# A change to a kernel

A Trainium2 kernel in Tile. Each change is traced through the code before it is run; then its result is given, and at the end why.

## The inputs

From the reference program:

~~~python
D_MODEL = 1024
BATCH = 1
SEQ = 512
DEPTH = 1
DEC_BATCH = 8
DEC_SEQ = 4
PAST_LEN = 4096
PAGE_SIZE = 128
N_RET_HEADS = 4
RET_HEAD_DIM = 256
D_RET = N_RET_HEADS * RET_HEAD_DIM
CHUNK = 128
D_CONV = D_MODEL
CONV_WIDTH = 31
N_MEM = 256
N_XA_HEADS = 4
XA_HEAD_DIM = 256
D_XA = N_XA_HEADS * XA_HEAD_DIM
N_BRANCH = 3
D_FF = 4 * D_MODEL
ROPE_BASE = 10000.0
EPS = 1e-6
D_IN = 4 * D_RET + 2 * D_CONV + D_XA + N_BRANCH * D_MODEL
SPLITS = (D_RET, 2 * D_RET, 3 * D_RET, 4 * D_RET, 4 * D_RET + 2 * D_CONV, 4 * D_RET + 2 * D_CONV + D_XA)
kernel_name = "gated_retention_conformer_memory_decoder_step"
_first_inputs = setup_inputs
_narrow_inputs = setup_inputs
~~~

The reference program's inputs, by name, type and shape:

~~~text
x_prompt: float32 [1, 512, 1024]
x_sample: float32 [8, 4, 1024]
mem_prompt: float32 [1, 256, 1024]
state_ret: float32 [1, 8, 4, 256, 256]
state_conv: float32 [1, 8, 30, 1024]
cache_mem_k: float32 [1, 8, 256, 4, 256]
cache_mem_v: float32 [1, 8, 256, 4, 256]
g_mix: float32 [1, 1024]
w_in: float32 [1, 1024, 10240]
ret_gn_g: float32 [1, 1024]
conv_w: float32 [1, 31, 1024]
conv_b: float32 [1, 1024]
conv_ln_g: float32 [1, 1024]
conv_ln_b: float32 [1, 1024]
w_conv_out: float32 [1, 1024, 1024]
w_out: float32 [1, 1024, 1024]
g_ffn: float32 [1, 1024]
w_up: float32 [1, 1024, 4096]
w_down: float32 [1, 4096, 1024]
g_mem: float32 [1, 1024]
w_mem_kv: float32 [1, 1024, 2048]
g_final: float32 [1024]
~~~

## The kernel

This version passes the check below. Parts that the changes do not touch are left out, as marked.

~~~python
from contextlib import ExitStack
import numpy as np
import concourse.bacc as bacc
import concourse.bass as bass
import concourse.tile as tile
from concourse import mybir
from concourse.bass_utils import run_bass_kernel_spmd
from concourse.masks import make_identity
F32 = mybir.dt.float32
F32R = mybir.dt.float32r
AF = mybir.ActivationFunctionType
ALU = mybir.AluOpType
AX = mybir.AxisListType
P = 128
D = 1024
NC8 = 8
SEQ = 512
NB = 8
NS = 4
TS = NB * NS
T = SEQ + TS
HALF = T // 2
NH = 4
NM = 256
CW = 31
EXT = CW - 1
XS = EXT + NS
NFF = 32
EPS = 1e-6
SCALE = 1.0 / 16.0
TAIL = EXT + NB * XS
SC_OFF = (0, 512, 896, 1152)
SC_W = 1280
VEC = {n: 8 * i for i, n in enumerate(
    ["g_mix", "gn", "conv_b", "ln_g", "ln_b", "g_ffn", "g_mem", "g_final"])}
NVEC = 64 + 8 * CW
C_KDEC = 0
C_GQ = 16
C_PAR = 20
C_G4 = 22
NCC = 26
GLU_AT = [2, 4, 12, 19, 25, 31, 37, 43]
NT = 7
PE_NS = dict(xa1=4500, xa2=1100, xa3=4500, xa4=220, ret_k=1100, ret_scores=3200, ret_intra_s=850, ret_v=1100,
             ret_o=5600, ret_state=2600, ret_back=1100, ret_upd=900)
def _free(ap):
    n = 1
    for s in ap.shape[1:]:
        n *= s
    return n
class Builder:
    def __init__(self, ctx, tc, a, o):
        self.tc, self.nc, self.a, self.o = tc, tc.nc, a, o
        self.sb = ctx.enter_context(tc.tile_pool(name="sb", bufs=1))
        self.ps = ctx.enter_context(tc.tile_pool(name="ps", bufs=1, space=bass.MemoryType.PSUM))
        self.posts = {}
        self.loaded = {}
        self.taps = []
        self.dve_ns = 0.0
        self.pe_ns = 0.0
        self.uid = 0
    def name(self, s):
        self.uid += 1
        return f"{s}_{self.uid}"
    def big(self, s, shape, dt=F32):
        return self.sb.tile(shape, dt, name=self.name(s), tag="B", bufs=7)
    def tmp(self, s, n=T, dt=F32):
        return self.sb.tile([P, n], dt, name=self.name(s), tag="T", bufs=NT)
    def small(self, s, dt=F32):
        return self.sb.tile([P, 2 * P], dt, name=self.name(s), tag="U", bufs=3)
    def const(self, s, shape, dt=F32):
        return self.sb.tile(shape, dt, name=s, tag=s)
    def bank(self, s):
        return self.ps.tile([P, 512], F32, name=self.name(s), tag="ax", bufs=4)
    def v(self, fn, out, *args, **kw):
        n = _free(out)
        self.dve_ns += 75 + n * {"tensor_scalar": 0.55, "reciprocal": 6.3}.get(fn, 1.05)
        return getattr(self.nc.vector, fn)(out, *args, **kw)
    def tt(self, out, x, y, op):
        self.v("tensor_tensor", out, x, y, op=op)
    def stt(self, out, x, s, y, op0, op1):
        self.v("scalar_tensor_tensor", out, x, s, y, op0=op0, op1=op1)
    def act(self, out, x, f, **kw):
        self.nc.scalar.activation(out, x, f, **kw)
    def split(self, hi, lo, src):
        self.nc.scalar.copy(hi, src)
        yield
        self.tt(lo, src, hi, ALU.subtract)
    def run(self, jobs, end=None):
        gens = []
        for j in jobs:
            g = j()
            if g is not None:
                gens.append(g)
        while gens:
            for g in list(gens):
                try:
                    next(g)
                except StopIteration:
                    gens.remove(g)
            if len(gens) == 1 and end is not None and self.taps and self.dve_ns < end:
                self.taps.pop(0)[1]()
    def mm3(self, out, wh, wl, xh, xl, start, stop):
        mm = self.nc.tensor.matmul
        mm(out, wh, xh, start=start, stop=False)
        mm(out, wh, xl, start=False, stop=False)
        mm(out, wl, xh, start=False, stop=stop)
    def vec(self, n, j):
        return self.vecs[:, VEC[n] + j: VEC[n] + j + 1]
    def post(self, t, fn, ns=0):
        self.posts.setdefault(t, []).append((fn, ns))
    @staticmethod
    def two(ap):
        return ap.rearrange("p (a b) -> p a b", a=2)
    def load(self, t):
        if t >= len(self.chunks) or "parts" in self.chunks[t]:
            return
        w, idx = self.chunks[t]["w"]
        self.loaded[t] = []
        for s in self.chunks[t]["ks"]:
            raw = self.sb.tile([P, 4, P], F32, name=self.name("raw"), tag="raw", bufs=4)
            self.nc.sync.dma_start(out=raw, in_=self.a[w][idx][:, 4 * s:4 * s + 4])
            self.loaded[t].append(raw)
    def prep(self, t):
        if t >= len(self.chunks) or "parts" in self.chunks[t]:
            return
        parts = []
        raws = self.loaded.pop(t)
        for raw in raws:
            hi = self.sb.tile([P, 4, P], F32R, name=self.name("whi"), tag="whi", bufs=4)
            lo = self.sb.tile([P, 4, P], F32R, name=self.name("wlo"), tag="wlo", bufs=4)
            self.nc.scalar.copy(hi, raw)
            parts.append((hi, lo))
        self.chunks[t]["parts"] = lambda: parts
        for raw, (hi, lo) in zip(raws, parts):
            yield
            self.tt(lo, raw, hi, ALU.subtract)
    def pe_cost(self, t):
        c = self.chunks[t]
        return len(c["hs"]) * len(c["ks"]) * 12 * (115 if c["n"] > 256 else 109)
    def step(self, t):
        c = self.chunks[t]
        mm = self.nc.tensor.matmul
        pt = self.ps.tile([P, 2, 512], F32, name=self.name("pp"), tag="pp", bufs=2)
        parts = c["parts"]()
        xh, xl = c["rhs"]()
        n, nk = c["n"], 4 * len(c["ks"])
        for k in range(nk):
            wh, wl = parts[k // 4][0][:, k % 4], parts[k // 4][1][:, k % 4]
            for w, x in ((wh, xh), (wh, xl), (wl, xh)):
                for s in c["hs"]:
                    mm(pt[:, s, :n], w, x[:, 4 * c["ks"][0] + k, s * n:(s + 1) * n],
                       start=(k == 0 and w is wh and x is xh),
                       stop=(k == nk - 1 and w is wl))
        self.pe_ns += self.pe_cost(t)
        self.dve_ns = max(self.dve_ns, self.pe_ns)
        posts = self.posts.pop(t, [])
        tails = [f() for f, _ in posts]
        self.pe_ns += sum(ns for _, ns in posts)
        end = self.pe_ns + self.pe_cost(t + 1) if t + 1 < len(self.chunks) else 0
        jobs = [lambda: c["evac"](pt), lambda: self.prep(t + 2)]
        tails = [f for f in tails if f is not None]
        if sum(ns for _, ns in posts) > 1500:
            self.run(jobs, end)
            self.run(tails, end)
        else:
            self.run(jobs + tails, end)
        self.load(t + 4)
        while self.taps and self.dve_ns < end:
            self.taps.pop(0)[1]()
    def flush(self, c):
        while self.taps and self.taps[0][0] <= c:
            self.taps.pop(0)[1]()
    def evac_mem(self, j):
        def f(pt):
            t = self.tmp("mkv", NM)
            self.nc.scalar.copy(t, pt[:, 0, :NM])
            self.store(self.o["mkv"][j], t)
            if j < 8:
                yield from self.split(self.mk[:, 0, j], self.mk[:, 1, j], pt[:, 0, :NM])
            else:
                self.post(self.index[("mem", j)] + 1, lambda: self.mv_transpose(j - 8, t), 250)
        return f
    def mv_transpose(self, j, t):
        b = self.bank("mvt")
        for nb in range(2):
            self.nc.tensor.transpose(b[:, nb * P:(nb + 1) * P], t[:, nb * P:(nb + 1) * P], self.ident)
        sl = slice(j * P, (j + 1) * P)
        return lambda: self.split(self.mv[:, 0, :, sl], self.mv[:, 1, :, sl], self.two(b[:, :2 * P]))
    def evac_qx(self, h, c):
        def f(pt):
            if h == 0 and c == 0:
                xw = self.big("xw", [P, 4 * T + 4 * SEQ], F32R)
                self.qx = xw[:, :4 * T].rearrange("p (s c t) -> p s c t", s=2, c=2)
                self.pT = xw[:, 4 * T:].rearrange("p (s c t) -> p s c t", s=2, c=2)
            src = pt[:, :, :HALF]
            self.sparse_q(c, pt[:, 1, HALF - TS:HALF])
            yield from self.split(self.two(self.qx[:, 0, c]), self.two(self.qx[:, 1, c]), src)
        return f
    def sparse_q(self, c, src, eng=None):
        s = src.rearrange("p (g w i) -> p g w i", w=2, i=NS)
        d = self.qsp[:, c].rearrange("p w (g r) -> p w g r", r=32)
        for w in range(2):
            self.nc.scalar.copy(d[:, w, :, NS * w:NS * w + NS], s[:, :, w])
    @staticmethod
    def valid(ap):
        return ap.rearrange("p (g r) -> p g r", r=32)[:, :, :2 * NS]
    @staticmethod
    def pack8(ap):
        return ap.rearrange("p (g r) -> p g r", r=2 * NS)
    def load_s8(self, src, key):
        t = self.sb.tile([P, 4, 2, 256], F32, name=self.name("s8"), tag="S8", bufs=2)
        self.nc.sync.dma_start(out=t, in_=src)
        self.s8[key] = t
    def xa1(self, h):
        sc = [self.bank("xs") for _ in range(3)]
        mm = self.nc.tensor.matmul
        for lb in range(4):
            out = sc[lb // 2][:, (lb % 2) * NM:(lb % 2) * NM + NM]
            for c in range(2):
                q = [self.qx[:, s, c, lb * P:(lb + 1) * P] for s in range(2)]
                k = [self.mk[:, s, 2 * h + c] for s in range(2)]
                self.mm3(out, q[0], q[1], k[0], k[1], c == 0, c == 1)
        for w in range(2):
            for c in range(2):
                for g in range(4):
                    mm(sc[2][32 * g:32 * g + 32, :NM], self.qsp[:, c, w, 32 * g:32 * g + 32],
                       self.s8[("k", w)][:, g, c], start=(w == 0 and c == 0), stop=(w == 1 and c == 1),
                       skip_group_check=True)
        def tail():
            for w in range(2):
                self.load_s8(self.a["cmv"][h, w], ("v", w))
            mx = self.sb.tile([P, 6], F32, name=self.name("mx"), tag="mx", bufs=1)
            nm = self.sb.tile([P, 6], F32, name=self.name("nm"), tag="nm", bufs=1)
            sm = self.sb.tile([P, 6], F32, name=self.name("sm"), tag="sm", bufs=1)
            rs = self.sb.tile([P, 6], F32, name=self.name("rs"), tag="rs", bufs=1)
            self.dve_ns += 1400
            for b in range(2):
                self.nc.vector.reduce_max(mx[:, 2 * b:2 * b + 2], self.two(sc[b]), axis=AX.X)
            self.nc.vector.reduce_max(mx[:, 4:5], sc[2][:, :NM], axis=AX.X)
            self.v("tensor_scalar", nm[:, :5], mx[:, :5], -SCALE, None, op0=ALU.mult)
            p4 = self.sb.tile([P, 4, NM], F32, name=self.name("p"), tag="P5")
            ps = self.sb.tile([P, NM], F32, name=self.name("psm"), tag="OS")
            self.p = [p4[:, i] for i in range(4)] + [ps]
            for lb in range(5):
                self.act(self.p[lb], sc[lb // 2][:, (lb % 2) * NM:(lb % 2) * NM + NM], AF.Exp,
                         bias=nm[:, lb:lb + 1], scale=SCALE, accum_out=sm[:, lb:lb + 1])
            yield
            yield
            yield
            self.v("reciprocal", rs[:, :5], sm[:, :5])
            for lb in range(5):
                self.act(self.p[lb], self.p[lb], AF.Copy, scale=rs[:, lb:lb + 1])
        return tail
    def xa2(self, h):
        tp = [self.bank("xt") for _ in range(3)]
        for nb in range(2):
            for lb in range(4):
                self.nc.tensor.transpose(tp[nb][:, lb * P:(lb + 1) * P], self.p[lb][:, nb * P:(nb + 1) * P],
                                         self.ident)
        for nb in range(2):
            self.nc.tensor.transpose(tp[2][:, nb * P:(nb + 1) * P], self.p[4][:, nb * P:(nb + 1) * P], self.ident)
        def tail():
            for nb in range(2):
                self.nc.scalar.copy(self.pT[:, 0, nb], tp[nb])
            for nb in range(2):
                yield
                self.tt(self.pT[:, 1, nb], tp[nb], self.pT[:, 0, nb], ALU.subtract)
            for nb in range(2):
                s = tp[2][:, nb * P:(nb + 1) * P].rearrange("p (g r) -> p g r", r=32)
                d = self.pm[:, nb].rearrange("p w (g r) -> p w g r", r=32)
                for w in range(2):
                    self.nc.scalar.copy(d[:, w, :, NS * w:NS * w + NS], s[:, :, NS * w:NS * w + NS])
        return tail
    def xa3(self, h):
        ob = [self.bank("xo") for _ in range(3)]
        mm = self.nc.tensor.matmul
        for c in range(2):
            for nb in range(2):
                sl = slice(h * 256 + c * P, h * 256 + (c + 1) * P)
                self.mm3(ob[c], self.mv[:, 0, nb, sl], self.mv[:, 1, nb, sl],
                         self.pT[:, 0, nb], self.pT[:, 1, nb], nb == 0, nb == 1)
        for w in range(2):
            for nb in range(2):
                for g in range(4):
                    mm(ob[2][32 * g:32 * g + 32, :256], self.pm[:, nb, w, 32 * g:32 * g + 32],
                       self.s8[("v", w)][:, g, nb], start=(w == 0 and nb == 0), stop=(w == 1 and nb == 1),
                       skip_group_check=True)
        def tail():
            for w in range(2):
                if h < 3:
                    self.load_s8(self.a["cmk"][h + 1, w], ("k", w))
                else:
                    self.load_s8(self.a["st"][0, w], ("s", w))
            for c in range(2):
                self.nc.scalar.copy(self.m[:, 2 * h + c, :SEQ], ob[c])
            self.os = self.sb.tile([P, 256], F32, name=self.name("os"), tag="OS")
            self.nc.scalar.copy(self.os, ob[2][:, :256])
        return tail
    def xa4(self, h):
        b = self.sample_back()
        def tail():
            for c in range(2):
                self.nc.scalar.copy(self.pack8(self.m[:, 2 * h + c, SEQ:]), self.valid(b[:, c * P:(c + 1) * P]))
        return tail
    def sample_back(self):
        b = self.bank("sb")
        for c in range(2):
            self.nc.tensor.transpose(b[:, c * P:(c + 1) * P], self.os[:, c * P:(c + 1) * P], self.ident)
        return b
    def evac_gate2(self, j):
        def f(pt):
            s = self.tmp("sg")
            self.act(self.two(s), pt[:, :, :HALF], AF.Sigmoid)
            yield
            self.tt(self.m[:, j], self.m[:, j], s, ALU.mult)
        return f
    def evac_a(self, c):
        def f(pt):
            self.abuf = self.tmp("a")
            self.nc.scalar.copy(self.two(self.abuf), pt[:, :, :HALF])
        return f
    def evac_gt(self, c):
        def f(pt):
            s = self.tmp("gt")
            self.act(self.two(s), pt[:, :, :HALF], AF.Sigmoid)
            if c >= 2:
                self.flush(c - 2)
            e = self.sb.tile([P, EXT + SEQ + NB * XS], F32, name=self.name("ext"), tag="ext", bufs=2)
            self.nc.vector.memset(e[:, :EXT], 0.0)
            es = e[:, EXT + SEQ:].rearrange("p (b x) -> p b x", x=XS)
            self.nc.sync.dma_start(out=e[:, EXT + SEQ:], in_=self.a["sconv"][:, c])
            yield
            self.tt(e[:, EXT:EXT + SEQ], self.abuf[:, :SEQ], s[:, :SEQ], ALU.mult)
            self.tt(es[:, :, EXT:], self.abuf[:, SEQ:].rearrange("p (b x) -> p b x", x=NS),
                    s[:, SEQ:].rearrange("p (b x) -> p b x", x=NS), ALU.mult)
            self.store(self.o["cs"][c], e[:, SEQ:])
            self.queue_conv(c, e, es)
        return f
    def queue_conv(self, c, e, es):
# ... lines 341 to 345 left out
        def tap(w):
            d = odd if w % 2 else y
            self.stt(d, e[:, w:w + SEQ], self.vecs[:, w0 + w:w0 + w + 1], d, ALU.mult, ALU.add)
        def join():
            self.tt(y, y, odd, ALU.add)
        def sample():
            cwb = self.vecs[:, w0:w0 + CW].unsqueeze(1).to_broadcast([P, NB, CW])
            r = self.sb.tile([P, NS, NB], F32, name=self.name("cr"), tag="cr", bufs=1)
            for i in range(0, NS, 2):
                pr = self.tmp("pr", 2 * NB * CW).rearrange("p (i b w) -> p i b w", i=2, b=NB)
                for d in range(2):
                    self.tt(pr[:, d], es[:, :, i + d:i + d + CW], cwb, ALU.mult)
                self.dve_ns += 580
                self.nc.vector.reduce_sum(r[:, i:i + 2], pr, axis=AX.X)
            self.v("tensor_scalar", self.y[:, c, SEQ:].rearrange("p (b i) -> p i b", i=NS), r,
                   self.vec("conv_b", c), None, op0=ALU.add)
        def total():
            if c == 0:
                self.ysum = self.sb.tile([P, T], F32, name="ysum", tag="ysum")
                self.v("tensor_copy", self.ysum, self.y[:, 0])
            else:
                self.tt(self.ysum, self.ysum, self.y[:, c], ALU.add)
        for w in range(2, CW):
            self.taps.append((c, lambda w=w: tap(w)))
        self.taps.append((c, sample))
        self.taps.append((c, join))
        self.taps.append((c, total))
    def evac_rope(self, which, h, c):
        def f(pt):
            src = pt[:, :, :HALF]
            cos, sin = self.two(self.cs[:, 0]), self.two(self.cs[:, 1])
            if c == 0:
                if which == "k":
                    self.kq = self.big("kq", [P, 2, 4, T], F32R)
                self.t1, self.t2 = self.tmp("t1"), self.tmp("t2")
                self.tt(self.two(self.t1), src, cos, ALU.mult)
                self.tt(self.two(self.t2), src, sin, ALU.mult)
                return
            t3, t4 = self.tmp("t3"), self.tmp("t4")
            self.tt(self.two(t3), src, sin, ALU.mult)
            self.tt(self.two(t4), src, cos, ALU.mult)
            self.tt(self.t1, self.t1, t3, ALU.subtract)
            self.tt(t4, t4, self.t2, ALU.add)
            base = 0 if which == "k" else 2
            full = (self.t1, t4)
            for d in range(2):
                self.nc.scalar.copy(self.kq[:, 0, base + d], full[d])
                if which == "q":
                    self.sparse_q(d, full[d][:, SEQ:])
            for d in range(2):
                yield
                self.tt(self.kq[:, 1, base + d], full[d], self.kq[:, 0, base + d], ALU.subtract)
            if which == "k":
                self.kf = full
                yield from self.stack_k([x[:, SEQ:] for x in full])
        return f
    def evac_v(self, h, c):
        def f(pt):
            t = self.tmp("vf")
            self.nc.scalar.copy(self.two(t), pt[:, :, :HALF])
            self.vf[c] = t
            if c == 0:
                self.vcat = self.small("vcat", F32R).rearrange("p (c s) -> p c s", c=2)
            lo = self.spread(self.vcat[:, c], t[:, SEQ:])
            yield
            self.tt(lo[:, :, 1], t[:, SEQ:].rearrange("p (b i) -> p b i", i=NS), lo[:, :, 0], ALU.subtract)
        return f
    def spread(self, dst, src):
        d = dst.rearrange("p (b w i) -> p b w i", w=4, i=NS)
        s = src.rearrange("p (b i) -> p b i", i=NS)
        self.nc.scalar.copy(d, s.unsqueeze(2).to_broadcast([P, NB, 4, NS]))
        return d
    def stack_k(self, src):
        self.kdup = self.small("kdup").rearrange("p (c s) -> p c s", c=2)
        self.kcat = self.small("kcat", F32R).rearrange("p (c s) -> p c s", c=2)
        t = self.sb.tile([P, 2, TS], F32, name=self.name("ks"), tag="ks", bufs=1)
        for c in range(2):
            self.tt(t[:, c], src[c], self.dec[:, SEQ + P:], ALU.mult)
        lo = [self.spread(self.kcat[:, c], t[:, c]) for c in range(2)]
        for c in range(2):
            self.spread(self.kdup[:, c], src[c])
        yield
        for c in range(2):
            self.tt(lo[c][:, :, 2], t[:, c].rearrange("p (b i) -> p b i", i=NS), lo[c][:, :, 0], ALU.subtract)
    def evac_g(self, c):
        def f(pt):
            s = self.tmp("sgm")
            self.act(self.two(s), pt[:, :, :HALF], AF.Sigmoid)
            yield
            self.w[c] = self.tmp("w")
            self.tt(self.two(self.w[c]), pt[:, :, :HALF], self.two(s), ALU.mult)
        return f
    def evac_gate0(self, c):
        def f(pt):
            s = self.tmp("sgm")
            self.act(self.two(s), pt[:, :, :HALF], AF.Sigmoid)
            yield
            self.tt(self.w[c], self.w[c], s, ALU.mult)
        return f
    def to_tokens(self, full, sp):
        b = [self.bank("tk") for _ in range(3)]
        for blk in range(4):
            for d in range(2):
                self.nc.tensor.transpose(b[blk // 2][:, (blk % 2) * 256 + d * P:(blk % 2) * 256 + (d + 1) * P],
                                         full[d][:, blk * P:(blk + 1) * P], self.ident)
        for d in range(2):
            self.nc.tensor.transpose(b[2][:, d * P:(d + 1) * P], sp[:, d].bitcast(F32), self.ident)
        return b
    def ret_k(self, h):
        b = self.to_tokens(self.kf, self.kcat)
        def tail():
            self.tm = self.big("tm", [P, 4, 4, 256], F32R)
            srcs = [b[i // 2][:, (i % 2) * 256:(i % 2) * 256 + 256] for i in range(4)]
            kds = [self.cc[:, C_KDEC + 4 * h + i:C_KDEC + 4 * h + i + 1] for i in range(4)]
            for i in range(4):
                self.act(self.tm[:, 0, i], srcs[i], AF.Copy, scale=kds[i])
            self.kst = self.sb.tile([P, 2, 256], F32R, name=self.name("kst"), tag="pk")
            for w in range(2):
                self.act(self.kst[:, w], b[2][:, :256], AF.Copy, scale=self.cc[:, C_PAR + w:C_PAR + w + 1])
            for i in range(4):
                yield
                self.stt(self.tm[:, 1, i], srcs[i], kds[i], self.tm[:, 0, i], ALU.mult, ALU.subtract)
        return tail
    def ret_scores(self, h):
        b = [self.bank("rs") for _ in range(4)]
        for jb in range(4):
# ... lines 472 to 476 left out
        def tail():
            self.sc = self.big("sc", [P, 2, SC_W], F32R)
            for pair in ((0, 1), (2, 3)):
                ts = []
                for jb in pair:
# ... lines 482 to 484 left out
                    self.nc.scalar.copy(self.sc[:, 0, o:o + n], t)
                    ts.append((t, o, n))
                    yield
                for t, o, n in ts:
                    self.tt(self.sc[:, 1, o:o + n], t, self.sc[:, 0, o:o + n], ALU.subtract)
                    yield
        return tail
    def ret_v(self, h):
        b = self.to_tokens(self.vf, self.vcat)
        def tail():
            for i in range(2):
                self.nc.scalar.copy(self.tm[:, 2, 2 * i:2 * i + 2], self.two(b[i]))
            self.nc.scalar.copy(self.vst, b[2][:, :256])
            for i in range(2):
                yield
                self.tt(self.tm[:, 3, 2 * i:2 * i + 2], self.two(b[i]), self.tm[:, 2, 2 * i:2 * i + 2], ALU.subtract)
        return tail
    def ret_intra_s(self, h):
        b = self.bank("is")
        mm = self.nc.tensor.matmul
        for c in range(2):
            for w in range(2):
                mm(b[:, :P], self.kdup[:, c], self.qsp[:, c, w], start=(c == 0 and w == 0), stop=(c == 1 and w == 1))
        def tail():
            self.scs = self.sb.tile([P, P], F32, name=self.name("scs"), tag="scs")
            self.tt(self.scs, b[:, :P], self.dec[:, SEQ:SEQ + P], ALU.mult)
        return tail
    def ret_o(self, h):
# ... lines 513 to 527 left out
        def tail():
            self.on = self.sb.tile([P, 4, 256], F32, name=self.name("on"), tag="P5")
            self.os = self.sb.tile([P, 256], F32, name=self.name("os"), tag="OS")
            st = self.sb.tile([P, 5, 6], F32, name=self.name("st"), tag="st", bufs=1)
            mv = self.sb.tile([P, 5, 2], F32, name=self.name("mv"), tag="mv", bufs=1)
            rs = self.sb.tile([P, 5], F32, name=self.name("rsg"), tag="rsg", bufs=1)
# ... lines 534 to 544 left out
            nb = self.sb.tile([P, 5], F32, name=self.name("nb"), tag="nbg", bufs=1)
            self.stt(nb, mv[:, :, 0], -1.0, rs, ALU.mult, ALU.mult)
            for i in range(5):
                dst = self.on[:, i] if i < 4 else self.os
                self.act(dst, srcs[i], AF.Identity, scale=rs[:, i:i + 1], bias=nb[:, i:i + 1])
        return tail
    def ret_state(self, h):
        b = self.bank("rst")
        for c in range(2):
            for jb in range(4):
                k = [self.tm[:, s, jb, c * P:(c + 1) * P] for s in range(2)]
                self.mm3(b[:, c * 256:(c + 1) * 256], k[0], k[1], self.tm[:, 2, jb], self.tm[:, 3, jb],
                         jb == 0, jb == 3)
        def tail():
            t = self.tmp("stp", 512)
            self.nc.scalar.copy(t, b)
            self.store(self.o["stp"][h], t)
        return tail
    def ret_back(self, h):
        b = [self.bank("rb") for _ in range(2)]
        for c in range(2):
# ... lines 566 to 568 left out
        def tail():
            for c in range(2):
                j = 2 * h + c
                gn = self.vec("gn", j)
                t = self.tmp("rm")
                self.stt(t[:, :SEQ], b[c], gn, self.w[c][:, :SEQ], ALU.mult, ALU.mult)
                self.stt(self.pack8(t[:, SEQ:]), self.valid(bs[:, c * P:(c + 1) * P]), gn,
                         self.pack8(self.w[c][:, SEQ:]), ALU.mult, ALU.mult)
                yield
                self.tt(self.m[:, j], self.m[:, j], t, ALU.add)
        return tail
    def ret_upd(self, h, w, gs):
        b = {g: self.bank("up") for g in gs}
        for c in range(2):
# ... lines 583 to 586 left out
        def tail():
            s8 = self.s8[("s", w)]
            g4 = self.cc[:, C_G4 + h:C_G4 + h + 1]
            for g in gs:
                self.stt(s8[:, g], s8[:, g], g4, self.two(b[g]), ALU.mult, ALU.add)
                yield
            self.store(self.o["sts"][h, w][:, gs[0]:gs[-1] + 1], s8[:, gs[0]:gs[-1] + 1])
        return tail
    def evac_gate1(self, j):
        def f(pt):
            if j == 0:
                self.g1 = self.big("g1", [P, NC8, T])
            self.act(self.two(self.g1[:, j]), pt[:, :, :HALF], AF.Sigmoid)
        return f
    def mean_of(self, src):
        b = [self.bank("mean") for _ in range(2)]
        for s in range(2):
            self.nc.tensor.matmul(b[s][:, :HALF], self.ones, src[:, s * HALF:(s + 1) * HALF], start=True, stop=True)
        return b
    def pipeline(self, key, n, stages):
        for i in range(n + max(d for d, _ in stages)):
            for d, f in stages:
                if 0 <= i - d < n:
                    self.taps.append((key, lambda f=f, c=i - d: f(c)))
    def ln_mean(self):
        self.flush(49)
        b = self.mean_of(self.ysum)
        def tail():
# ... lines 615 to 617 left out
            self.vsum = self.sb.tile([P, T], F32, name="vsum", tag="ysum")
            sqs = {}
            def sub(c):
                self.tt(self.y[:, c], self.y[:, c], mean, ALU.subtract)
                sqs[c] = self.vsum if c == 0 else self.tmp("sq")
                self.act(sqs[c], self.y[:, c], AF.Square)
            def add(c):
                self.tt(self.vsum, self.vsum, sqs[c], ALU.add)
            self.pipeline(50, NC8, [(0, sub), (2, lambda c: add(c) if c else None)])
        return tail
    def ln_var(self):
        self.flush(50)
        b = self.mean_of(self.vsum)
# ... lines 631 to 638 left out
            def scale(c):
                self.tt(self.y[:, c], self.y[:, c], r, ALU.mult)
                z, s = zs[c] = self.tmp("z"), self.tmp("zs")
                self.act(z, self.y[:, c], AF.Identity, scale=self.vec("ln_g", c), bias=self.vec("ln_b", c))
                self.act(s, z, AF.Sigmoid)
            def silu(c):
                z, s = zs[c]
                self.tt(z, z, s, ALU.mult)
                self.nc.scalar.copy(self.yh[:, c], z)
            def low(c):
                self.tt(self.yl[:, c], zs[c][0], self.yh[:, c], ALU.subtract)
            self.pipeline(51, NC8, [(0, scale), (1, silu), (2, low)])
        return tail
    def conv_rhs(self):
        self.flush(51)
        return self.yh, self.yl
    def evac_conv_out(self, j):
        def f(pt):
            if j == 0:
                self.mh = self.big("mh", [P, NC8, T], F32R)
                self.ml = self.big("ml", [P, NC8, T], F32R)
            t = self.tmp("co")
            self.tt(self.two(t), pt[:, :, :HALF], self.two(self.g1[:, j]), ALU.mult)
            self.tt(t, t, self.m[:, j], ALU.add)
            yield from self.split(self.mh[:, j], self.ml[:, j], t)
        return f
    def evac_out(self, j):
        def f(pt):
            if j == 0:
                self.x1 = self.big("x1", [P, NC8, T])
                self.h2h = self.big("h2h", [P, NC8, T], F32R)
                self.h2l = self.big("h2l", [P, NC8, T], F32R)
                self.ssq = self.sb.tile([P, T], F32, name="ssq", tag="ysum")
            self.tt(self.two(self.x1[:, j]), pt[:, :, :HALF], self.two(self.xin[j]), ALU.add)
            gf = self.vec("g_ffn", j)
            self.act(self.h2h[:, j], self.x1[:, j], AF.Copy, scale=gf)
            sq = self.ssq if j == 0 else self.tmp("sq")
            self.act(sq, self.x1[:, j], AF.Square)
            yield
            self.stt(self.h2l[:, j], self.x1[:, j], gf, self.h2h[:, j], ALU.mult, ALU.subtract)
            if j:
                self.tt(self.ssq, self.ssq, sq, ALU.add)
        return f
    def ffn_scale(self):
        b = self.mean_of(self.ssq)
        def tail():
            self.rs2 = self.sb.tile([P, T], F32, name="rs2", tag="cossin")
            for s in range(2):
                self.v("tensor_scalar", self.rs2[:, s * HALF:(s + 1) * HALF], b[s][:, :HALF], EPS, None, op0=ALU.add)
            self.v("reciprocal", self.rs2, self.rs2)
        return tail
    def evac_up(self, g, k):
        def f(pt):
            if k == 0 and g == 0:
                self.ah = self.big("ah", [P, NC8, T], F32R)
                self.al = self.big("al", [P, NC8, T], F32R)
            r, t = self.tmp("r"), self.tmp("r2")
            ps = pt[:, :, :HALF]
            self.stt(self.two(r), ps, 0.0, self.two(self.rs2), ALU.max, ALU.mult)
            self.tt(self.two(t), ps, self.two(r), ALU.mult)
            yield from self.split(self.ah[:, k], self.al[:, k], t)
        return f
    def evac_down(self, g, j):
        def f(pt):
            x = self.two(self.x1[:, j])
            self.tt(x, pt[:, :, :HALF], x, ALU.add)
        return f
    def resident_load(self, j):
        self.wres[j] = self.tmp("wres", 512)
        self.nc.sync.dma_start(out=self.wres[j], in_=self.a["w_down"][24 + j][:, 4:8].rearrange("p k c -> p (k c)"))
    def resident(self, j):
        w = self.wres[j]
        if j == 0:
            self.rh = self.big("rh", [P, NC8, 4, P], F32R)
            self.rl = {}
        if j % 4 == 0:
            self.rl[j // 4] = self.sb.tile([P, 4, 4, P], F32R, name=self.name("rl"), tag="S8", bufs=2)
        return lambda: self.split(self.rh[:, j], self.rl[j // 4][:, j % 4], w.rearrange("p (k c) -> p k c", k=4))
    def evac_last(self, s, j):
        def f(pt):
            sl = slice(s * HALF, (s + 1) * HALF)
            x = self.x1[:, j, sl]
            self.tt(x, pt[:, s, :HALF], x, ALU.add)
            if j == 0:
                if s == 0:
                    self.fsqt = self.sb.tile([P, T], F32, name="fsq", tag="ysum")
                self.fsq[s] = self.fsqt[:, sl]
            sq = self.tmp("sq", HALF) if j else self.fsq[s]
            self.act(sq, x, AF.Square)
            self.fsq7[s] = sq
            if 0 < j < 7:
                yield
                self.tt(self.fsq[s], self.fsq[s], sq, ALU.add)
        return f
    def final(self, s):
        b = self.bank("fin")
        self.nc.tensor.matmul(b[:, :HALF], self.ones, self.fsq[s], start=True, stop=False)
        self.nc.tensor.matmul(b[:, :HALF], self.ones, self.fsq7[s], start=False, stop=True)
        def tail():
            sl = slice(s * HALF, (s + 1) * HALF)
            r = self.tmp("fr", HALF)
            self.act(r, b[:, :HALF], AF.Sqrt, bias=self.epsc)
            self.v("reciprocal", r, r)
            def item(j):
                x = self.x1[:, j, sl]
                self.stt(x, x, self.vec("g_final", j), r, ALU.mult, ALU.mult)
                if j % 2:
                    self.nc.sync.dma_start(out=self.o["y"][s][:, j - 1:j + 1], in_=self.x1[:, j - 1:j + 1, sl])
            self.taps += [(70 + s, lambda j=j: item(j)) for j in range(NC8)]
        return tail
    def store(self, dst, src):
        self.post_now_store.append((dst, src))
    def cur(self, key):
        return self.index[key]
    def build(self):
        nc = self.nc
# ... lines 755 to 757 left out
        nc.scalar.dma_start(out=self.vecs, in_=self.a["vecs"])
        memt = self.sb.tile([P, 2, D], F32, name="memt", tag="S8", bufs=2)
        base = [("mem", j) for j in range(16)]
        mix = [("qx", 0, 0), ("qx", 0, 1), ("qx", 1, 0), ("qx", 1, 1), ("qx", 2, 0), ("qx", 2, 1), ("g2", 0), ("g2", 1),
               ("qx", 3, 0), ("qx", 3, 1)] + [("g2", j) for j in range(2, 8)]
        for h in range(NH):
            for n in ("k", "q", "v"):
                mix += [(n, h, 0), (n, h, 1)]
            for c in range(2):
                mix += [("g", h, c), ("g0", h, c)]
        seq = list(base)
        glu = 0
        for i, k in enumerate(mix):
            while glu < 8 and GLU_AT[glu] == i:
                seq += [("a", glu), ("gt", glu)]
                glu += 1
            seq.append(k)
        seq += [("g1", j) for j in range(8)] + [("co", j) for j in range(8)] + [("wo", j) for j in range(8)]
        for g in range(4):
            if g < 3:
                seq += [("up", g, k) for k in range(8)] + [("dn", g, j) for j in range(8)]
        seq += [("up", 3, k) for k in range(4)] + [("dn", 3, j) for j in range(8)]
        seq += [("up", 3, k) for k in range(4, 8)]
        seq += [("last", s, j) for s in range(2) for j in range(8)]
        self.index = {k: i for i, k in enumerate(seq)}
        ix = self.index
        hx = lambda: (self.hh, self.hl)
        self.chunks = []
        for k in seq:
            n = k[0]
            d = dict(hs=(0, 1), ks=(0, 1), n=HALF, rhs=hx)
            if n == "mem":
                d.update(w=("w_mem_kv", k[1]), hs=(0,), n=NM, rhs=lambda: (self.memh, self.meml),
                         evac=self.evac_mem(k[1]))
            elif n == "qx":
                d.update(w=("w_in", 48 + 2 * k[1] + k[2]), evac=self.evac_qx(k[1], k[2]))
            elif n == "g2":
                d.update(w=("w_in", 72 + k[1]), evac=self.evac_gate2(k[1]))
            elif n == "a":
                d.update(w=("w_in", 32 + k[1]), evac=self.evac_a(k[1]))
            elif n == "gt":
                d.update(w=("w_in", 40 + k[1]), evac=self.evac_gt(k[1]))
            elif n in ("k", "q"):
                d.update(w=("w_in", (8 if n == "k" else 0) + 2 * k[1] + k[2]), evac=self.evac_rope(n, k[1], k[2]))
            elif n == "v":
                d.update(w=("w_in", 16 + 2 * k[1] + k[2]), evac=self.evac_v(k[1], k[2]))
            elif n == "g":
                d.update(w=("w_in", 24 + 2 * k[1] + k[2]), evac=self.evac_g(k[2]))
            elif n == "g0":
                d.update(w=("w_in", 56 + 2 * k[1] + k[2]), evac=self.evac_gate0(k[2]))
            elif n == "g1":
                d.update(w=("w_in", 64 + k[1]), evac=self.evac_gate1(k[1]))
            elif n == "co":
                d.update(w=("w_conv_out", k[1]), rhs=self.conv_rhs, evac=self.evac_conv_out(k[1]))
            elif n == "wo":
                d.update(w=("w_out", k[1]), rhs=lambda: (self.mh, self.ml), evac=self.evac_out(k[1]))
            elif n == "up":
                d.update(w=("w_up", 8 * k[1] + k[2]), rhs=lambda: (self.h2h, self.h2l), evac=self.evac_up(k[1], k[2]))
            elif n == "dn":
                d.update(w=("w_down", 8 * k[1] + k[2]), rhs=lambda: (self.ah, self.al),
                         evac=self.evac_down(k[1], k[2]))
                if k[1] == 3:
                    d.update(ks=(0,))
            else:
                d.update(ks=(1,), hs=(k[1],), rhs=lambda: (self.ah, self.al), evac=self.evac_last(k[1], k[2]),
                         parts=lambda j=k[2]: [(self.rh[:, j], self.rl[j // 4][:, j % 4])])
            self.chunks.append(d)
        for s in range(2):
            nc.sync.dma_start(out=memt[:, s], in_=self.a["mem"][s * P:(s + 1) * P])
        self.load(0)
        self.load(1)
        self.cc = self.const("cc", [P, NCC])
        nc.scalar.dma_start(out=self.cc, in_=self.a["cc"])
        xt = self.big("xt", [P, 4, D])
        xs = self.sb.tile([TS, D], F32, name="xs", tag="P5")
        for s in range(2):
            nc.sync.dma_start(out=xt[:, 2 * s:2 * s + 2],
                              in_=self.a["xp"][2 * s * P:2 * (s + 1) * P].rearrange("(s p) d -> p s d", p=P))
        nc.sync.dma_start(out=xs, in_=self.a["xs"])
        self.epsc = self.const("epsc", [P, 1])
        nc.vector.memset(self.epsc, EPS)
        self.ident = self.const("ident", [P, P])
        make_identity(nc, self.ident)
        self.ones = self.const("ones", [P, P])
        nc.vector.memset(self.ones, 1.0 / D)
        self.qsp = self.const("qsp", [P, 2, 2, P])
        self.vst = self.const("vst", [P, 256], F32R)
        self.pm = self.sb.tile([P, 2, 2, P], F32, name="pm", tag="pk")
        for t in (self.qsp, self.pm):
            nc.gpsimd.memset(t, 0.0)
        rstd = self.sb.tile([P, 7], F32, name="rstd", tag="rstd")
        dump = self.tmp("dump", 1)
        self.act(dump, self.epsc, AF.Sqrt)
        def square(x, i):
            p = x.shape[0]
            self.act(self.sb.tile([P, D], F32, name=self.name("sqd"), tag="ext", bufs=2)[:p], x, AF.Square,
                     accum_out=rstd[:p, i:i + 1])
        def normalise(xs, i):
            p = xs[0].shape[0]
            r = rstd[:p, i:i + len(xs)]
            self.act(r, r, AF.Sqrt, scale=1.0 / D, bias=self.epsc[:p])
            self.v("reciprocal", r, r)
            for n, x in enumerate(xs):
                self.v("tensor_scalar", x, x, r[:, n:n + 1], None, op0=ALU.mult)
        memhl = self.big("memhl", [P, 2, NC8, NM], F32R)
        self.memh, self.meml = memhl[:, 0], memhl[:, 1]
        for s in range(2):
            square(memt[:, s], s)
        normalise([memt[:, 0], memt[:, 1]], 0)
        def mem_split(g):
            b = self.bank("mt")
            for k in range(2):
                for s in range(2):
                    nc.tensor.transpose(b[:, k * NM + s * P:k * NM + (s + 1) * P],
                                        memt[:, s, (2 * g + k) * P:(2 * g + k + 1) * P], self.ident)
            for k in range(2):
                gm, src = self.vec("g_mem", 2 * g + k), b[:, k * NM:(k + 1) * NM]
                self.act(self.memh[:, 2 * g + k], src, AF.Copy, scale=gm)
                yield
                self.stt(self.meml[:, 2 * g + k], src, gm, self.memh[:, 2 * g + k], ALU.mult, ALU.subtract)
        self.run([lambda: self.prep(0), lambda: mem_split(0), lambda: mem_split(1)])
        self.run([lambda: mem_split(2), lambda: mem_split(3), lambda: self.prep(1)])
        self.load(2)
        self.load(3)
        self.mk = self.big("mk", [P, 2, 8, NM], F32R)
        self.mv = self.big("mv", [P, 2, 2, D], F32R)
        def x_square(i):
            square(xt[:, i] if i < 4 else xs, 2 + i)
        def x_transpose(k):
            b = self.bank("xt")
            for s in range(4):
                nc.tensor.transpose(b[:, s * P:(s + 1) * P], xt[:, s, k * P:(k + 1) * P], self.ident)
            def tail():
                if k == 0:
                    self.hh = self.big("hh", [P, NC8, T], F32R)
                    self.hl = self.big("hl", [P, NC8, T], F32R)
                gm = self.vec("g_mix", k)
                self.act(self.hh[:, k, :SEQ], b, AF.Copy, scale=gm)
                yield
                self.stt(self.hl[:, k, :SEQ], b, gm, self.hh[:, k, :SEQ], ALU.mult, ALU.subtract)
            return tail
        def xs_transpose():
            b = self.bank("xst")
            for k in range(NC8):
                nc.tensor.transpose(b[:, k * TS:(k + 1) * TS], xs[:, k * P:(k + 1) * P], self.ident[:TS, :TS])
            def tail():
                g = self.vecs[:, VEC["g_mix"]:VEC["g_mix"] + 8].unsqueeze(2).to_broadcast([P, NC8, TS])
                t = self.tmp("xsg", NC8 * TS).rearrange("p (k t) -> p k t", k=NC8)
                self.tt(t, b[:, :NC8 * TS].rearrange("p (k t) -> p k t", k=NC8), g, ALU.mult)
                yield from self.split(self.hh[:, :, SEQ:], self.hl[:, :, SEQ:], t)
            return tail
        for i in range(5):
            self.post(1 + i, lambda i=i: (lambda: x_square(i)))
        self.post(4, lambda: (lambda: normalise([xt[:, 0], xt[:, 1]], 2)))
        self.post(5, lambda: (lambda: normalise([xt[:, 2], xt[:, 3]], 4)))
        self.post(6, lambda: (lambda: normalise([xs], 6)))
        for k in range(NC8):
            self.post(7 + k, lambda k=k: x_transpose(k), 450)
        self.post(15, xs_transpose, 250)
        def consts():
            def tail():
                self.m = self.big("m", [P, NC8, T])
                self.y = self.big("y", [P, NC8, T])
                for w in range(2):
                    self.load_s8(self.a["cmk"][0, w], ("k", w))
                self.cs = self.const("cossin", [P, 2, T])
                nc.sync.dma_start(out=self.cs, in_=self.a["cs"])
            return tail
        self.post(ix[("mem", 15)], consts)
        def at(key, d, fn, *args):
            self.post(ix[key] + d, lambda: fn(*args), PE_NS.get(fn.__name__, 0))
        for h in range(NH):
            at(("qx", h, 1), 1, self.xa1, h)
            at(("qx", h, 1), 3, self.xa2, h)
            at(("qx", h, 1), 4, self.xa3, h)
            at(("qx", h, 1), 5, self.xa4, h)
            assert ix[("g2", 2 * h)] > ix[("qx", h, 1)] + 5
            if h < 3:
                assert ix[("qx", h + 1, 1)] + 1 > ix[("qx", h, 1)] + 4
        def dec_load(h):
            def tail():
                self.dec = self.sb.tile([P, SEQ + P + TS], F32, name=self.name("dec"), tag="dec")
                nc.sync.dma_start(out=self.dec, in_=self.a["dec"][h])
            return tail
        for h in range(NH):
            at(("k", h, 0), 0, dec_load, h)
            at(("k", h, 1), 2, self.ret_k, h)
            at(("q", h, 1), 2, self.ret_scores, h)
            at(("v", h, 1), 1, self.ret_intra_s, h)
            at(("v", h, 1), 2, self.ret_v, h)
            at(("v", h, 1), 3, self.ret_o, h)
            at(("g0", h, 1), 0, self.ret_state, h)
            at(("g0", h, 1), 1, self.ret_back, h)
            for i in range(4):
                at(("g0", h, 1), (2, 3, 4, 4)[i], self.ret_upd, h, i // 2, (2 * (i % 2), 2 * (i % 2) + 1))
            if h < 3:
                for w in range(2):
                    at(("g0", h, 1), 5 + 2 * w, self.load_s8, self.a["st"][h + 1, w], ("s", w))
        at(("g", 3, 0), 0, self.ln_mean)
        at(("g1", 1), 0, self.ln_var)
        self.fsq, self.fsq7, self.wres = {}, {}, {}
        for j in range(NC8):
            at(("dn", 3, j), 0, self.resident_load, j)
            at(("dn", 3, j), 1, self.resident, j)
        at(("last", 1, 1), 0, self.final, 0)
        self.xin = {}
        def xin_load(j):
            def tail():
                self.xin[j] = self.tmp("xin")
                nc.sync.dma_start(out=self.xin[j], in_=self.a["xT"][:, j])
            return tail
        for j in range(8):
            at(("wo", j), -2, xin_load, j)
        at(("wo", 7), 1, self.ffn_scale)
        pending = []
        for t in range(len(self.chunks)):
            self.step(t)
            for dst, src in pending:
                nc.sync.dma_start(out=dst, in_=src)
            pending = self.post_now_store
            self.post_now_store = []
        self.run([self.final(1)])
        self.flush(99)
def _constants():
    f = np.float32
    inv = np.power(10000.0, -np.arange(0, 256, 2, dtype=f).astype(np.float64) / 256).astype(f)
    pos = np.concatenate([np.arange(SEQ), np.tile(4096 + np.arange(NS), NB)]).astype(f)
    ang = (pos[None, :] * inv[:, None]).astype(np.float64)
    cs = np.stack([np.cos(ang), np.sin(ang)], axis=1).astype(f)
    gam = 1.0 - np.exp2(-5.0 - np.arange(NH, dtype=np.float64))
    j = np.arange(P)
    diff = np.arange(SEQ)[None, :] - j[:, None]
    dec = np.where(diff >= 0, gam[:, None, None] ** np.maximum(diff, 0)[None], 0.0) * SCALE
    s = np.arange(P)
    ok, b, i = (s % 32) < 8, 2 * (s // 32) + (s % 32) // 4, s % 4
    b2, part = s // 16, (s % 16) // 4
    same = (part < 2)[:, None] & ok[None, :] & (b2[:, None] == b[None, :]) & (i[:, None] <= i[None, :])
    msk = np.where(same[None], gam[:, None, None] ** (-(i[None, :, None] + 1.0)), 0.0) * SCALE
    kds = gam[:, None, None] ** (3.0 - np.tile(np.arange(NS), NB)[None, None, :]) * SCALE + np.zeros((1, P, 1))
    cc = np.zeros((P, NCC))
    for h in range(NH):
        for blk in range(4):
            cc[:, C_KDEC + 4 * h + blk] = gam[h] ** (511 - (P * blk + j)) * SCALE
        cc[:, C_GQ + h] = gam[h] ** (i + 1.0)
        for w in range(2):
            cc[:, C_PAR + w] = (b2 % 2 == w) & (part < 3)
        cc[:, C_G4 + h] = gam[h] ** 4
    return cs, np.concatenate([dec, msk, kds], axis=2).astype(f), cc.astype(f)
def _tiles(w):
    k, n = w.shape
    return w.reshape(k // D, NC8, P, n // P, P).transpose(0, 3, 2, 1, 4).reshape(-1, P, NC8, P)
def _rows(x):
    return x.reshape(x.shape[0], NC8, P).transpose(2, 1, 0)
def kernel(**inputs):
    f = {k: np.asarray(v) for k, v in inputs.items()}
    cs, dec, cc = _constants()
    xs = np.concatenate([f["x_prompt"][0], f["x_sample"].reshape(TS, D)], axis=0)
    cols = [f[n].reshape(NC8, P).T for n in
            ("g_mix", "ret_gn_g", "conv_b", "conv_ln_g", "conv_ln_b", "g_ffn", "g_mem", "g_final")]
    cols.append(f["conv_w"][0].reshape(CW, NC8, P).transpose(2, 1, 0).reshape(P, NC8 * CW))
    sconv = np.zeros((P, NC8, NB, XS), np.float32)
    sconv[:, :, :, :EXT] = f["state_conv"][0].reshape(NB, EXT, NC8, P).transpose(3, 2, 0, 1)
    ck = f["cache_mem_k"][0].reshape(4, 2, NM, NH, 2, P).transpose(3, 1, 5, 0, 4, 2)
    cv = f["cache_mem_v"][0].reshape(4, 2, 2, P, NH, 256).transpose(4, 1, 3, 0, 2, 5)
    st = f["state_ret"][0].reshape(4, 2, NH, 2, P, 256).transpose(2, 1, 4, 0, 3, 5)
    ins = {
        "xT": _rows(xs), "xp": f["x_prompt"][0], "xs": f["x_sample"].reshape(TS, D), "mem": f["mem_prompt"][0],
        "vecs": np.concatenate(cols, axis=1),
        "cs": cs, "dec": dec, "cc": cc,
        "sconv": sconv.reshape(P, NC8, NB * XS), "cmk": ck, "cmv": cv, "st": st,
        "w_mem_kv": _tiles(f["w_mem_kv"][0]), "w_in": _tiles(f["w_in"][0]),
        "w_conv_out": _tiles(f["w_conv_out"][0]), "w_out": _tiles(f["w_out"][0]),
        "w_up": _tiles(f["w_up"][0]), "w_down": _tiles(f["w_down"][0]),
    }
    ins = {k: np.ascontiguousarray(v) for k, v in ins.items()}
    outs = {"y": (2, P, NC8, HALF), "mkv": (16, P, NM), "stp": (NH, P, 512), "sts": (NH, 2, P, 4, 2, 256),
            "cs": (NC8, P, TAIL)}
    nc = bacc.Bacc("TRN2", target_bir_lowering=False, num_devices=1)
    a = {k: nc.dram_tensor("in_" + k, v.shape, F32, kind="ExternalInput").ap() for k, v in ins.items()}
    o = {k: nc.dram_tensor("out_" + k, s, F32, kind="ExternalOutput").ap() for k, s in outs.items()}
    with tile.TileContext(nc) as tc, ExitStack() as ctx:
        b = Builder(ctx, tc, a, o)
        ctx.enter_context(tc.manual_schedule())
        b.build()
    r = run_bass_kernel_spmd(nc, [{"in_" + k: v for k, v in ins.items()}], core_ids=[0]).results[0]
    r = {k: np.asarray(r["out_" + k]) for k in outs}
    y = r["y"].transpose(0, 3, 2, 1).reshape(T, D)
    kv = r["mkv"].reshape(2, NH, 256, NM).transpose(0, 3, 1, 2)
    stp = r["stp"].reshape(NH, P, 2, 256).transpose(0, 2, 1, 3).reshape(1, 1, NH, 256, 256)
    sts = r["sts"].transpose(3, 1, 0, 4, 2, 5).reshape(1, NB, NH, 256, 256)
    tail = r["cs"].reshape(D, TAIL)
    cps = tail[:, :EXT].T.reshape(1, 1, EXT, D)
    css = tail[:, EXT:].reshape(D, NB, XS)[:, :, NS:].transpose(1, 2, 0).reshape(1, NB, EXT, D)
    c = np.ascontiguousarray
    return (c(y[:SEQ].reshape(1, SEQ, D)), c(y[SEQ:].reshape(NB, NS, D)), c(stp), c(cps),
            c(kv[0][None, None]), c(kv[1][None, None]), c(sts), c(css))
~~~

## The check

Each version is built for the chip and then run in the instruction-level simulator with its race detector on. The run must end, and the outputs must be finite and agree with the reference within bounds. A version can fail by a data race, a semaphore race, a deadlock, NaN or inf, wrong values, a read of memory that it has not written, or a refusal by the build. The simulator fills memory that was never written with NaN and refuses most reads of bytes that still belong to an earlier tile. Tile gives a tile its slot at its first write; tiles of one tag take their slots in the order in which the code first writes them, while other ready work may be reordered; a deadlock over slots is found when the kernel is built.

## Change 1, to the kernel above

~~~diff
--- before.py
+++ after.py
@@ -41,8 +41,9 @@
 NCC = 26
 GLU_AT = [2, 4, 12, 19, 25, 31, 37, 43]
 NT = 7
-PE_NS = dict(xa1=4500, xa2=1100, xa3=4500, xa4=220, ret_k=1100, ret_scores=3200, ret_intra_s=850, ret_v=1100,
-             ret_o=5600, ret_state=2600, ret_back=1100, ret_upd=900)
+PE_NS = dict(xa1=(4500, 3), xa2=(1100, 3), xa3=(4500, 3), xa4=(220, 1), ret_k=(1100, 3), ret_scores=(3200, 4),
+             ret_intra_s=(850, 1), ret_v=(1100, 3), ret_o=(5600, 3), ret_state=(2600, 1), ret_back=(1100, 3),
+             ret_upd=(430, 2), ln_mean=(900, 2), ln_var=(900, 2), ffn_scale=(900, 2), final=(900, 1))
 def _free(ap):
     n = 1
     for s in ap.shape[1:]:
@@ -107,8 +108,8 @@
         mm(out, wl, xh, start=False, stop=stop)
     def vec(self, n, j):
         return self.vecs[:, VEC[n] + j: VEC[n] + j + 1]
-    def post(self, t, fn, ns=0):
-        self.posts.setdefault(t, []).append((fn, ns))
+    def post(self, t, fn, ns=0, banks=1):
+        self.posts.setdefault(t, []).append((fn, ns, banks))
     @staticmethod
     def two(ap):
         return ap.rearrange("p (a b) -> p a b", a=2)
@@ -155,12 +156,19 @@
         self.pe_ns += self.pe_cost(t)
         self.dve_ns = max(self.dve_ns, self.pe_ns)
         posts = self.posts.pop(t, [])
-        tails = [f() for f, _ in posts]
-        self.pe_ns += sum(ns for _, ns in posts)
+        self.pe_ns += sum(ns for _, ns, _ in posts)
         end = self.pe_ns + self.pe_cost(t + 1) if t + 1 < len(self.chunks) else 0
         jobs = [lambda: c["evac"](pt), lambda: self.prep(t + 2)]
-        tails = [f for f in tails if f is not None]
-        if sum(ns for _, ns in posts) > 1500:
+        tails, banks = [], 0
+        for f, _, nb in posts:
+            if banks + nb > 4:
+                self.run(jobs + tails, end)
+                jobs, tails, banks = [], [], 0
+            g = f()
+            banks += nb
+            if g is not None:
+                tails.append(g)
+        if sum(ns for _, ns, _ in posts) > 1500:
             self.run(jobs, end)
             self.run(tails, end)
         else:
@@ -925,7 +933,7 @@
             return tail
         self.post(ix[("mem", 15)], consts)
         def at(key, d, fn, *args):
-            self.post(ix[key] + d, lambda: fn(*args), PE_NS.get(fn.__name__, 0))
+            self.post(ix[key] + d, lambda: fn(*args), *PE_NS.get(fn.__name__, (0, 0)))
         for h in range(NH):
             at(("qx", h, 1), 1, self.xa1, h)
             at(("qx", h, 1), 3, self.xa2, h)
@@ -949,7 +957,7 @@
             at(("g0", h, 1), 0, self.ret_state, h)
             at(("g0", h, 1), 1, self.ret_back, h)
             for i in range(4):
-                at(("g0", h, 1), (2, 3, 4, 4)[i], self.ret_upd, h, i // 2, (2 * (i % 2), 2 * (i % 2) + 1))
+                at(("g0", h, 1), (2, 2, 3, 3)[i], self.ret_upd, h, i // 2, (2 * (i % 2), 2 * (i % 2) + 1))
             if h < 3:
                 for w in range(2):
                     at(("g0", h, 1), 5 + 2 * w, self.load_s8, self.a["st"][h + 1, w], ("s", w))
~~~

### Trace

1. The diff, hunk by hunk.
 - `PE_NS` values become `(ns, banks)` pairs. `ret_upd` drops from 900 to 430, and `ln_mean`, `ln_var`, `ffn_scale` and `final` gain entries.
 - `post` stores triples, with `banks=1` by default.
 - `step` calls posts one at a time. When the count passes 4 it runs `jobs + tails` early and empties both lists. It touches the emission order around the PSUM tag "ax" (4 slots).
 - `at` unpacks the pair, defaulting to `(0, 0)`.
 - The `ret_upd` offsets go from (2,3,4,4) to (2,2,3,3). This touches `s8`, `kst`, `vst`, the "ax" banks and the `sts` stores.

2. Plumbing. Every consumer of `self.posts` in `step` unpacks three fields: `sum(ns for _, ns, _ in posts)` twice and `for f, _, nb in posts`. Direct calls such as `self.post(15, xs_transpose, 250)` take banks=1. `evac_mem` posts to `index + 1`, after `posts.pop(t)` has taken the current list, so an early run of `jobs` cannot alter the list being walked. `fn.__name__` of a bound method is its plain name, and `load_s8`, `resident` and the loaders fall to (0, 0). The plumbing holds.

3. Indices. mem occupies 0–15, and mix item i sits at 16 + i + 2·(glu pairs inserted so far). Head 0 has k at 38, 39; q at 40, 43; v at 44, 45; `("g0",0,1)` at 51. Head 1 has k at 52, 53; q1 at 55; v1 at 59; g01 at 63. Head 2 has k1 at 67, q1 at 69, v1 at 71, g01 at 77. Head 3 has k1 at 79, q1 at 81, v1 at 83, `("g",3,0)` at 84, g01 at 87. g1 starts at 88.

4. Where does the early run fire? Step 15 has three posts, so 3 banks. Steps 22, 26 and 30 have `xa4` then `xa1`: 1 + 3 = 4, not above 4. Step 53 has two `ret_upd`: 4. Step 84 has `ret_intra_s` and `ln_mean`: 3. Step 89 has two `ret_upd` of head 3 and then `ln_var`: 2 + 2 + 2 = 6, so the early run fires there. The scores steps 45, 57, 71 and 83 hold 4 alone. Only step 89 takes the new path.

5. Step 89 by hand. Both `ret_upd` calls emit matmuls into four "ax" tiles. `run` then executes `evac_gate1`, `prep(91)` and both tails; each tail reads its two banks in `stt`, then queues its store. Only then does `ln_var` call `flush(50)` and take two banks, whose earlier tiles already have their readers in the code. Afterwards `jobs` is empty, 430 + 430 + 900 = 1760 exceeds 1500, `run([])` does nothing and `run(tails)` runs the `ln_var` tail. Is the evacuation lost or run twice? No: `jobs, tails, banks = [], [], 0` follows its single run. The pipeline taps of key 51 are appended inside the `ln_var` tail, after `flush(50)` has drained key 50.

6. Does earlier `ret_upd` read something not yet written? Head 0 now runs it at 53, 53, 54, 54. `kst` is written by the `ret_k` tail at 41, `vst` by the `ret_v` tail at 47, and `s8[("s", w)]` is loaded at 33 by `xa3(3)`. The multiply lines are left out, but all three of these precede 53. For head 1, the `st` loads come at 56 and 58, `kst` at 55 and `vst` at 61, with updates at 65 and 66. Head 2 loads at 68 and 70 and updates at 79 and 80; head 3 loads at 82 and 84 and updates at 89 and 90. Each write comes first.

7. Could the in-place `s8` update overtake a reader of the old state? `ret_o` is at 48, 62, 74 and 86, and every update comes at least three steps later in code, so Tile sees the read before the write. The replacement load at 56 needs the head 0 stores done: the w=0 stores are queued at 53 and issued after step 54; the w=1 stores are queued at 54 and issued after 55. Both precede the loads at 56 and 58 in code.

8. `kst` has tag "pk" with one slot. Head 1's `kst` is first written by the `ret_k` tail at 55, and head 0's last reader is now at 54. Previously head 0's last two updates and head 1's `ret_k` shared step 55, asking for 7 banks; that overlap is gone. Heads 2 to 3 part likewise, 80 against 81.

9. Four "up" banks in one step: can this deadlock? The tails at 53 share a `run` with `evac_rope`, which reads `pt` of tag "pp", not "ax". The evacuation does not depend on the update matmuls, and the tails' vector work waits only for matmuls already emitted. No TensorE instruction ahead of those matmuls needs what the tails free, except tiles with readers in earlier code. No cycle forms in the printed lines.

10. Pacing changes which taps are popped when, so the "T" tag (7 slots) needs a count. In steps 84 to 88 the square pipeline keeps at most three `sq` live, since `add` trails `sub` by two; allow one more for the mean, whose lines are left out. At the end of 84: `vf` two, `w[0]`, mean, `sq` three make 7. At 85 the `ret_v` transposes end `vf` before the evacuation's `sgm`. At 87: `stp`, `w` two, mean, `sq` three make 7. At 88 the square pipeline is done, and `w` two, `stp`, `rm` make 4. These reach but do not pass seven. The `ret_o` lines that might add more are left out.

11. Step 84 now sums to 850 + 900 = 1750, so the evacuation finishes before the `ret_intra_s` and `ln_mean` tails. That shortens `sgm`'s overlap with the new taps. `ret_intra_s` and `ln_mean` have already issued their matmuls, `scs` is first needed by `ret_o` at 86, and the taps list is empty after `flush(49)`.

12. Conv taps before 84 pop later, because `pe_ns` falls by 4·900 − 4·430 = 1880 per head. They stay bounded by `self.flush(c - 2)` before `ext` is reallocated and by `flush(49)` in `ln_mean`. At step 74, a flush adds one `pr` to `abuf`, `gt` and `w[0]`: small. At 78, `w` two, `stp`, `t1`, `t2`, `rm` make 6, and `odd` gives 7 at most.

13. PSUM meaning is untouched: groups still start with their own `start` flag, and no new pair shares a bank, since each `up` tile is its own bank. The Trainium skill's PSUM page warns of engines meeting in one bank × quadrant; separate tiles and Tile's tracking close that here. No operand, dtype or tile size changes, so neither space nor legality moves.

14. Weighing. No certain fault was found. The riskiest change is the tap pacing against the seven "T" slots around 84 to 88, closed by the counts in step 10 as far as the lines are printed. The riskiest new access is the earlier `s8` update, closed by `ret_o` standing at offset 3 after `("v", h, 1)`, ahead of `("g0", h, 1)` + 2. A pass is forecast; a slot deadlock is the residual danger.

Verdict before the run: it passes the check (chance of passing: 88 in 100).

### Result

The version passed the check.

## Why change 1 passed

A near version deadlocked:

~~~text
DeadlockException: Deadlock detected!
Tile mean_1119_7815 (needed by I-7817, InstMatmult from kernel.py::604) is waiting for a slot of tag 'ax' of pool 'ps' (bufs=4); all of that tag's slots are held by up_1115_7803, up_1116_7804, up_1117_7809, up_1118_7810.
Tile raw_1143_7928 (needed by I-7929, InstDMACopy from kernel.py::122) is waiting for a slot of tag 'raw' of pool 'sb' (bufs=4); all of that tag's slots are held by raw_1112_7749, raw_1113_7751, raw_1128_7838, raw_1129_7840.
If the tiles on a line above must be live at the same time, raise bufs= for their tag or give some of them another tag.
  line 1038, in kernel: with tile.TileContext(nc) as tc, ExitStack() as ctx:
~~~

From that version to this one:

~~~diff
--- before.py
+++ after.py
@@ -42,6 +42,7 @@
 GLU_AT = [2, 4, 12, 19, 25, 31, 37, 43]
 NT = 7
-PE_NS = dict(xa1=4500, xa2=1100, xa3=4500, xa4=220, ret_k=1100, ret_scores=3200, ret_intra_s=850, ret_v=1100,
-             ret_o=5600, ret_state=2600, ret_back=1100, ret_upd=900)
+PE_NS = dict(xa1=(4500, 3), xa2=(1100, 3), xa3=(4500, 3), xa4=(220, 1), ret_k=(1100, 3), ret_scores=(3200, 4),
+             ret_intra_s=(850, 1), ret_v=(1100, 3), ret_o=(5600, 3), ret_state=(2600, 1), ret_back=(1100, 3),
+             ret_upd=(430, 2), ln_mean=(900, 2), ln_var=(900, 2), ffn_scale=(900, 2), final=(900, 1))
 def _free(ap):
     n = 1
@@ -108,6 +109,6 @@
     def vec(self, n, j):
         return self.vecs[:, VEC[n] + j: VEC[n] + j + 1]
-    def post(self, t, fn, ns=0):
-        self.posts.setdefault(t, []).append((fn, ns))
+    def post(self, t, fn, ns=0, banks=1):
+        self.posts.setdefault(t, []).append((fn, ns, banks))
     @staticmethod
     def two(ap):
@@ -156,10 +157,17 @@
         self.dve_ns = max(self.dve_ns, self.pe_ns)
         posts = self.posts.pop(t, [])
-        tails = [f() for f, _ in posts]
-        self.pe_ns += sum(ns for _, ns in posts)
+        self.pe_ns += sum(ns for _, ns, _ in posts)
         end = self.pe_ns + self.pe_cost(t + 1) if t + 1 < len(self.chunks) else 0
         jobs = [lambda: c["evac"](pt), lambda: self.prep(t + 2)]
-        tails = [f for f in tails if f is not None]
-        if sum(ns for _, ns in posts) > 1500:
+        tails, banks = [], 0
+        for f, _, nb in posts:
+            if banks + nb > 4:
+                self.run(jobs + tails, end)
+                jobs, tails, banks = [], [], 0
+            g = f()
+            banks += nb
+            if g is not None:
+                tails.append(g)
+        if sum(ns for _, ns, _ in posts) > 1500:
             self.run(jobs, end)
             self.run(tails, end)
@@ -926,5 +934,5 @@
         self.post(ix[("mem", 15)], consts)
         def at(key, d, fn, *args):
-            self.post(ix[key] + d, lambda: fn(*args), PE_NS.get(fn.__name__, 0))
+            self.post(ix[key] + d, lambda: fn(*args), *PE_NS.get(fn.__name__, (0, 0)))
         for h in range(NH):
             at(("qx", h, 1), 1, self.xa1, h)
~~~

The weak place is `step` at chunk 89, where two head-3 `ret_upd` posts meet `ln_var`: 2 + 2 + 2 = 6 tiles of tag `ax`, which has 4 slots. The deciding rule is in the code and the message: a tile that finds its tag full needs releases that do not depend on it.

In the near version `tails = [f() for f, _ in posts]` emits the matmuls of all three posts first. The four `up` tiles take every slot, and the `mean` matmul waits, as the message says (`mean_1119_7815`, held by `up_1115_7803` to `up_1118_7810`). The releasing `stt` lines come later. `run` also starts the `ln_var` tail before the last of them, so vector work needing `mean` likely stands ahead of them in that engine's order; those lines are left out and the message does not name the pair. The `raw` wait is likely downstream.

Here `if banks + nb > 4:` runs `jobs + tails` before `ln_var` is called, so all four `stt` reads precede `mean`.

The starting kernel spread the updates at (2,3,4,4), leaving 2 + 2 banks at 89. Its 7-bank meeting at 55 with `ret_k` passed: there the four update `stt` lines precede `ret_k`'s first `stt`.

On a chip. No chip run of this version is shown, and a pass in the simulator leaves that open.

The trace in hindsight. Step 5 decided it, on step 4's count: 2 + 2 + 2 = 6 at chunk 89, with the early `run` placing the readers before `ln_var` takes its banks. That is what the near run confirms. Step 6 rested on left-out multiply lines of `ret_upd`, steps 7 and 11 on left-out `ret_o` lines, and step 10 assumed one tile for the left-out mean. The pass settles step 10's doubt about the seven `T` slots and step 9's about four `up` banks, for this build. The last step ranked the `T` pacing as the riskiest change, whereas the near version shows that the `ax` meeting at 89 was the place that breaks.

To carry over. When posts are moved onto one step, add up the bank slots of all posts that share it, and check that the reads releasing the earlier tiles are emitted before vector work waiting on the post that exceeds the count.
